# Phase 0 routing: the first PEER head's query projection and key scores split into two key halves across PE, ACT and DVE

A Trainium2 kernel in raw Bass, reviewed for correctness before it was run.

## The reference

~~~python
import jax, jax.numpy as jnp
from jax import lax
import numpy as np
D_MODEL = 1024
BATCH = 1
SEQ = 256
DEPTH = 2
N_A_LAYERS = DEPTH // 2
N_B_LAYERS = DEPTH - N_A_LAYERS
EPS = 1e-6
HG_EXPAND = 128
HG_HEADS = D_MODEL // HG_EXPAND
HG_DK = D_MODEL // HG_HEADS
HG_DV = D_MODEL // HG_HEADS
HG_CHUNK = 64
DIL_GROUPS = ((128, 1), (512, 4), (2048, 16))
N_GROUPS = len(DIL_GROUPS)
HEAD_DIM = 128
KV_PER_GROUP = 2
Q_PER_KV = 2
Q_WIDTH = N_GROUPS * KV_PER_GROUP * Q_PER_KV * HEAD_DIM
KV_WIDTH = N_GROUPS * KV_PER_GROUP * HEAD_DIM
ATT_OUT_WIDTH = KV_PER_GROUP * Q_PER_KV * HEAD_DIM
ROT_DIM = HEAD_DIM // 4
ROPE_THETA = 500000.0
Q_BLOCK = 128
PEER_HEADS = 8
PEER_TOPK = 16
N_KEYS = 128
N_EXPERTS = N_KEYS * N_KEYS
PEER_DKEY = 256
PEER_CHUNK = 128
kernel_name = "yoco_hgrn2_dilated_attn_peer"
def rmsnorm(x, g):
    xf = x.astype(jnp.float32)
    y = xf * lax.rsqrt(jnp.mean(xf * xf, axis=-1, keepdims=True) + EPS)
    return (y * g.astype(jnp.float32)).astype(x.dtype)
def rope_partial(x, pos):
    half = ROT_DIM // 2
    inv = ROPE_THETA ** (-jnp.arange(half, dtype=jnp.float32) * 2.0 / ROT_DIM)
    ang = pos.astype(jnp.float32)[:, None] * inv[None, :]
    ang = ang.reshape((1, pos.shape[0]) + (1,) * (x.ndim - 3) + (half,))
    cos, sin = jnp.cos(ang), jnp.sin(ang)
    xr = x[..., :ROT_DIM].astype(jnp.float32)
    x1, x2 = xr[..., :half], xr[..., half:]
    rot = jnp.concatenate([x1 * cos - x2 * sin, x2 * cos + x1 * sin], axis=-1)
    return jnp.concatenate([rot.astype(x.dtype), x[..., ROT_DIM:]], axis=-1)
def hgrn2_mixer(h, norm_g, w_in, lb, out_g, w_out):
    B, S, _ = h.shape
    nc = S // HG_CHUNK
    xn = rmsnorm(h, norm_g)
    q, fr, i, g = jnp.split(xn @ w_in, 4, axis=-1)
    q = jax.nn.silu(q.astype(jnp.float32))
    f = lb + (1.0 - lb) * jax.nn.sigmoid(fr.astype(jnp.float32))
    k = 1.0 - f
    logf = jnp.log(f)
    def to_chunks(t, d):
        return t.astype(jnp.float32).reshape(B, nc, HG_CHUNK, HG_HEADS, d).transpose(1, 0, 3, 2, 4)
    qc, kc, gc = to_chunks(q, HG_DK), to_chunks(k, HG_DK), to_chunks(logf, HG_DK)
    vc = to_chunks(i, HG_DV)
    causal = jnp.tril(jnp.ones((HG_CHUNK, HG_CHUNK), dtype=bool))
    def step(state, inp):
        qt, kt, vt, gt = inp
        b = jnp.cumsum(gt, axis=-2)
        inter = jnp.einsum('bhcd,bhde->bhce', qt * jnp.exp(b), state)
        diff = b[:, :, :, None, :] - b[:, :, None, :, :]
        decay = jnp.exp(jnp.where(causal[None, None, :, :, None], diff, -jnp.inf))
        scores = jnp.einsum('bhid,bhijd,bhjd->bhij', qt, decay, kt)
        intra = jnp.einsum('bhij,bhje->bhie', scores, vt)
        b_last = b[:, :, -1:, :]
        new_state = jnp.exp(b_last[:, :, 0, :])[..., None] * state + jnp.einsum(
            'bhjd,bhje->bhde', kt * jnp.exp(b_last - b), vt)
        return new_state, inter + intra
    s0 = jnp.zeros((B, HG_HEADS, HG_DK, HG_DV), jnp.float32)
    _, o = lax.scan(step, s0, (qc, kc, vc, gc))
    o = o.transpose(1, 0, 3, 2, 4).reshape(B, S, HG_HEADS, HG_DV)
    o = rmsnorm(o, out_g) * jax.nn.silu(g.astype(jnp.float32).reshape(B, S, HG_HEADS, HG_DV))
    return o.reshape(B, S, D_MODEL).astype(h.dtype) @ w_out
def shared_kv(h, kv_norm, w_kv, k_norm):
    B, S, _ = h.shape
    pos = jnp.arange(S)
    k, v = jnp.split(rmsnorm(h, kv_norm) @ w_kv, 2, axis=-1)
    k = k.reshape(B, S, N_GROUPS, KV_PER_GROUP, HEAD_DIM)
    v = v.reshape(B, S, N_GROUPS, KV_PER_GROUP, HEAD_DIM)
    k = rope_partial(rmsnorm(k, k_norm), pos)
    return k, v
def dilated_attention(h, k, v, norm_g, w_q, q_norm, w_o):
    B, S, _ = h.shape
    pos = jnp.arange(S)
    q = (rmsnorm(h, norm_g) @ w_q).reshape(B, S, N_GROUPS, KV_PER_GROUP, Q_PER_KV, HEAD_DIM)
    q = rope_partial(rmsnorm(q, q_norm), pos)
    scale = HEAD_DIM ** -0.5
    def block(s0):
        t = s0 + jnp.arange(Q_BLOCK)
        qb = lax.dynamic_slice_in_dim(q, s0, Q_BLOCK, axis=1)
        outs, lses = [], []
        for gi, (w, d) in enumerate(DIL_GROUPS):
            m = jnp.arange(w // d + 1)
            idx = t[:, None] - d * m[None, :]
            valid = idx >= 0
            idxc = jnp.maximum(idx, 0)
            kg = jnp.take(k[:, :, gi], idxc, axis=1)
            vg = jnp.take(v[:, :, gi], idxc, axis=1)
            s = jnp.einsum('bqkrd,bqmkd->bqkrm', qb[:, :, gi], kg).astype(jnp.float32) * scale
            s = jnp.where(valid[None, :, None, None, :], s, -jnp.inf)
            lse = jax.nn.logsumexp(s, axis=-1)
            p = jnp.exp(s - lse[..., None])
            o = jnp.einsum('bqkrm,bqmkd->bqkrd', p.astype(vg.dtype), vg)
            outs.append(o.astype(jnp.float32))
            lses.append(lse)
        alpha = jax.nn.softmax(jnp.stack(lses, axis=0), axis=0)
        comb = jnp.sum(alpha[..., None] * jnp.stack(outs, axis=0), axis=0)
        return comb.astype(h.dtype)
    starts = jnp.arange(S // Q_BLOCK) * Q_BLOCK
    o = lax.map(block, starts)
    o = jnp.moveaxis(o, 0, 1).reshape(B, S, ATT_OUT_WIDTH)
    return o @ w_o
def peer(h, norm_g, w_q, sub_keys, u, v):
    B, S, D = h.shape
    T = B * S
    half = PEER_DKEY // 2
    xn = rmsnorm(h, norm_g).reshape(T, D)
    q = (xn @ w_q).reshape(T, PEER_HEADS, PEER_DKEY)
    s1 = jnp.einsum('thd,nd->thn', q[..., :half], sub_keys[0]).astype(jnp.float32)
    s2 = jnp.einsum('thd,nd->thn', q[..., half:], sub_keys[1]).astype(jnp.float32)
    v1, i1 = lax.top_k(s1, PEER_TOPK)
    v2, i2 = lax.top_k(s2, PEER_TOPK)
    cand = (v1[..., :, None] + v2[..., None, :]).reshape(T, PEER_HEADS, PEER_TOPK * PEER_TOPK)
    cs, ci = lax.top_k(cand, PEER_TOPK)
    e1 = jnp.take_along_axis(i1, ci // PEER_TOPK, axis=-1)
    e2 = jnp.take_along_axis(i2, ci % PEER_TOPK, axis=-1)
    experts = (e1 * N_KEYS + e2).reshape(T, PEER_HEADS * PEER_TOPK)
    gates = jax.nn.softmax(cs, axis=-1).reshape(T, PEER_HEADS * PEER_TOPK)
    def chunk(args):
        xc, ec, gc = args
        uc = jnp.take(u, ec, axis=0)
        z = jnp.einsum('td,ted->te', xc, uc).astype(jnp.float32)
        act = jax.nn.gelu(z) * gc
        vc = jnp.take(v, ec, axis=0)
        return jnp.einsum('te,ted->td', act.astype(vc.dtype), vc)
    nch = T // PEER_CHUNK
    out = lax.map(chunk, (xn.reshape(nch, PEER_CHUNK, D),
                          experts.reshape(nch, PEER_CHUNK, -1),
                          gates.reshape(nch, PEER_CHUNK, -1)))
    return out.reshape(B, S, D).astype(h.dtype)
def setup_inputs(seed: int = 0) -> dict:
    key = jax.random.key(seed)
    ks = jax.random.split(key, 20)
    nrm = jax.random.normal
    D = D_MODEL
    return {
        "x": nrm(ks[0], (BATCH, SEQ, D), jnp.float32),
        "hgrn_norm": 1.0 + 0.02 * nrm(ks[1], (N_A_LAYERS, D), jnp.float32),
        "hgrn_w_in": nrm(ks[2], (N_A_LAYERS, D, 4 * D), jnp.float32) * D ** -0.5,
        "hgrn_lb_logits": 0.1 * nrm(ks[3], (N_A_LAYERS + 1, D), jnp.float32),
        "hgrn_out_norm": 1.0 + 0.02 * nrm(ks[4], (N_A_LAYERS, HG_DV), jnp.float32),
        "hgrn_w_out": nrm(ks[5], (N_A_LAYERS, D, D), jnp.float32) * D ** -0.5,
        "kv_norm": 1.0 + 0.02 * nrm(ks[6], (D,), jnp.float32),
        "w_kv": nrm(ks[7], (D, 2 * KV_WIDTH), jnp.float32) * D ** -0.5,
        "k_norm": 1.0 + 0.02 * nrm(ks[8], (HEAD_DIM,), jnp.float32),
        "attn_norm": 1.0 + 0.02 * nrm(ks[9], (N_B_LAYERS, D), jnp.float32),
        "w_q": nrm(ks[10], (N_B_LAYERS, D, Q_WIDTH), jnp.float32) * D ** -0.5,
        "q_norm": 1.0 + 0.02 * nrm(ks[11], (N_B_LAYERS, HEAD_DIM), jnp.float32),
        "w_o": nrm(ks[12], (N_B_LAYERS, ATT_OUT_WIDTH, D), jnp.float32) * ATT_OUT_WIDTH ** -0.5,
        "ffn_norm": 1.0 + 0.02 * nrm(ks[13], (DEPTH, D), jnp.float32),
        "peer_w_q": nrm(ks[14], (DEPTH, D, PEER_HEADS * PEER_DKEY), jnp.float32) * D ** -0.5,
        "peer_sub_keys": nrm(ks[15], (DEPTH, 2, N_KEYS, PEER_DKEY // 2), jnp.float32) * (PEER_DKEY // 2) ** -0.5,
        "peer_u": nrm(ks[16], (DEPTH, N_EXPERTS, D), jnp.float32) * D ** -0.5,
        "peer_v": nrm(ks[17], (DEPTH, N_EXPERTS, D), jnp.float32) * PEER_HEADS ** -0.5,
    }
def reference(x, hgrn_norm, hgrn_w_in, hgrn_lb_logits, hgrn_out_norm, hgrn_w_out,
              kv_norm, w_kv, k_norm, attn_norm, w_q, q_norm, w_o,
              ffn_norm, peer_w_q, peer_sub_keys, peer_u, peer_v):
    lbs = jnp.cumsum(jax.nn.softmax(hgrn_lb_logits.astype(jnp.float32), axis=0), axis=0)
    h = x
    k_sh, v_sh = None, None
    for layer in range(DEPTH):
        if layer < N_A_LAYERS:
            h = h + hgrn2_mixer(h, hgrn_norm[layer], hgrn_w_in[layer], lbs[layer],
                                hgrn_out_norm[layer], hgrn_w_out[layer]).astype(h.dtype)
        else:
            if layer == N_A_LAYERS:
                k_sh, v_sh = shared_kv(h, kv_norm, w_kv, k_norm)
            j = layer - N_A_LAYERS
            h = h + dilated_attention(h, k_sh, v_sh, attn_norm[j], w_q[j],
                                      q_norm[j], w_o[j]).astype(h.dtype)
        h = h + peer(h, ffn_norm[layer], peer_w_q[layer], peer_sub_keys[layer],
                     peer_u[layer], peer_v[layer]).astype(h.dtype)
    return h
_drawn_inputs = setup_inputs
def setup_inputs(seed=0):
    import zlib
    import numpy as np
    out = dict(_drawn_inputs(seed))
    spreads = {}
    factors = {'kv_norm': 5.058, 'k_norm': 6.104, 'attn_norm': 7.297, 'q_norm': 6.089}
    for name, (base, spread) in spreads.items():
        noise = np.random.default_rng([zlib.crc32(name.encode()), seed]).standard_normal(out[name].shape)
        drawn = base * np.exp(spread * noise) if base else spread * noise
        out[name] = __import__('jax').numpy.asarray(drawn.astype(out[name].dtype))
    for name, factor in factors.items():
        out[name] = (out[name] * factor).astype(out[name].dtype)
    return out
~~~

## The kernel before

This version passed the check below.

Parts that the change does not touch are left out, as marked.

~~~python
import concourse.bass as bass
from concourse import mybir
from contextlib import ExitStack
F32 = mybir.dt.float32
U32 = mybir.dt.uint32
U8 = mybir.dt.uint8
ALU = mybir.AluOpType
ACT = mybir.ActivationFunctionType
AX = mybir.AxisListType
P = 128
D = 1024
KT_D = D // P
TILES = 2
EPS = 1e-6
HG_HEADS = D // P
LEVELS = 7
ORDER = (0, LEVELS, *range(1, LEVELS))
HALF = P // 2
HD = 128
N_GROUPS, KV_PER_GROUP, Q_PER_KV = 3, 2, 2
NQH = N_GROUPS * KV_PER_GROUP * Q_PER_KV
NKH = N_GROUPS * KV_PER_GROUP
NJH = KV_PER_GROUP * Q_PER_KV
HALF_ROT = HD // 8
HEADS = 8
TOPK = 16
PART = 2
PARTS = ((0, 1), (1, 1), (2, 2), (4, 2), (6, 2))
N_KEYS = 128
N_EXPERTS = N_KEYS * N_KEYS
PHASES = 4
RING = 8
GROUPS = TOPK // RING
ROUNDS = HEADS * GROUPS
SLOTS = HEADS * TOPK
WRING = 4
CHUNK = 2048
PACK = 2
TOK = P // PACK
GELU_CUBE = 0.044715
GELU_SCALE = 0.7978845608028654
LOWEST = -3.0e38
EARLY, LATER, LATE = 3, 7, 3
ROW_LINKS = 4
PIECES = (((0, 512, 2, 0), (512, 256, 1, 512), (768, 256, 1, 0)), ((0, 512, 1, 0), (512, 512, 1, 512)))
RSQRT_SEED = float(0x5F3759DF)
W_IN, W_OUT, W_KV, W_Q, W_O, W_P0, W_P1, W_END = 0, 16, 20, 26, 32, 34, 42, 50
LAYER_ROWS = ((*range(W_IN, W_KV), *range(W_P0, W_P1)), (*range(W_KV, W_P0), *range(W_P1, W_END)))
LENT, AHEAD = 7, 3
LENT_FIRST = W_KV
LENT_OF = (RING // 2, LENT - RING // 2)
# ... lines 52 to 68 left out
CHUNKS, HOMES, RINGED, KEPT = place_chunks()
GAIN_ROWS = 5
ROW_HG, ROW_KV, ROW_ATT, ROW_F0, ROW_F1 = range(GAIN_ROWS)
GAIN_HG = GAIN_KV = 0
GAIN_F0 = GAIN_F1 = 1
GAIN_ATT = 2
PLANS = {
# ... lines 76 to 96 left out
class Count:
    def __init__(self):
# ... lines 99 to 103 left out
        self.met = {}
    def next(self, name, n=1):
        self.met[name] = self.met.get(name, 0) + n
        return self.met[name]
def build(nc, x_d, wall_d, gains_d, lb_d, headg_d, rope_d, amask_d, lmask_d, ident_d, iota_d, skt_d,
          u_d, v_d, out_d):
    ctx = ExitStack()
    with ctx:
        def sb(name, shape, dt=F32):
            return ctx.enter_context(nc.sbuf_tensor(name, shape, dt))
        def sem(name):
            return ctx.enter_context(nc.semaphore(name))
# ... lines 116 to 185 left out
        def pb(name, width):
            return ctx.enter_context(nc.psum_tensor(name, [P, width], F32))
# ... lines 188 to 195 left out
        gain_in = sem("gain_in")
        w_in = [sem(f"w_in{r}") for r in range(WRING)]
        lent_in = [sem("lent_in_u"), sem("lent_in_v")]
        lent_free = sem("lent_free")
        ahead_in = sem("ahead_in")
        arena_free = sem("arena_free")
        kept_in = sem("kept_in")
        w_used = sem("w_used")
        bank_read = sem("bank_read")
        u_in = [sem(f"u_in{r}") for r in range(RING)]
        v_in = [sem(f"v_in{r}") for r in range(RING)]
# ... lines 207 to 210 left out
        ez_ready = sem("ez_ready")
        act_ready = sem("act_ready")
        diag_ready = sem("diag_ready")
        acc_done = sem("acc_done")
        stack_ready = sem("stack_ready")
        tokens_ready = sem("tokens_ready")
        acc_read = sem("acc_read")
        dve_rows = sem("dve_rows")
        dve_side = sem("dve_side")
        act_side = sem("act_side")
        to_transpose = sem("to_transpose")
        transposed = sem("transposed")
        transposes_read = sem("transposes_read")
        argument = sem("argument")
        value = sem("value")
        projected = sem("projected")
        operands = sem("operands")
        pair_full = sem("pair_full")
        pair_read = sem("pair_read")
        state_full = sem("state_full")
        state_read = sem("state_read")
        probs_ready = sem("probs_ready")
        pv_done = sem("pv_done")
        scored = sem("scored")
        cleared = sem("cleared")
        factor_ready = sem("factor_ready")
        mixed = sem("mixed")
        stored = sem("stored")
        PHASE_OF = [(0, 0), (0, 1), (1, 0), (1, 1)]
        block = ctx.enter_context(nc.Block())
        def half(c):
            return slice(c * TOK, (c + 1) * TOK)
        def turned(a, phase, p):
            lo, heads = PARTS[p]
            first = phase % 2 * SLOTS + lo * TOPK
            return a[:, first:first + heads * TOPK].rearrange("p (n q c) -> p n q c", n=heads, c=PACK)
        def by_slot(a, heads):
            return a[:, 0:heads, :].rearrange("p n (q s) -> p n q s", s=PACK)
        def run(rows_of, mixer, route):
            def side(phase):
                yield from mixer(phase)
                yield from route(phase)
            parts = {}
            for parts[0] in side(0):
                pass
            for phase in range(PHASES):
                following = side(phase + 1) if phase + 1 < PHASES else iter(())
                plan = PLANS[phase]
                for done, kinds in enumerate(plan):
                    rows_of(phase, done, done + 1)
                    for kind in kinds:
                        if kind == "R":
                            next(parts[phase])
                        else:
                            parts[phase + 1] = next(following)
                if len(plan) < ROUNDS:
                    rows_of(phase, len(plan), ROUNDS - GROUPS)
                    rows_of(phase, ROUNDS - GROUPS, ROUNDS)
                assert next(following, None) is None and next(parts[phase], None) is None
        @block.sync
        def _(sp):
            def gain(n, row):
                return gains[:, n, :], gains_d[row:row + 1, :].to_broadcast([P, D])
            sp.dma_start(h[:, 0, :], x_d[0]).then_inc(x_in, 16)
            for dst, src in (gain(GAIN_HG, ROW_HG), (ident[:, :], ident_d), (lbl[:, :, :], lb_d)):
                sp.dma_start(dst, src).then_inc(consts_in, 16)
            sp.sem_inc(w_used, WRING)
            def load(n):
                src = wall_d[CHUNKS[n]]
                kind, at = HOMES[n]
                if kind == "ring":
                    if at >= WRING:
                        sp.wait_ge(w_used, WRING + RINGED[at - WRING] + 1)
                    sp.dma_start(w_ring[:, at % WRING, :], src).then_inc(w_in[at % WRING], 16)
                elif kind == "lent":
                    sp.dma_start(lent[at], src).then_inc(lent_in[2 * at // RING], 16)
                elif kind == "ahead":
                    sp.dma_start(ahead[at], src).then_inc(ahead_in, 16)
                elif n in KEPT[0::2]:
                    if n > KEPT[0]:
                        sp.wait_ge(w_used, WRING + KEPT[1] + 1)
                    sp.dma_start(kept[:, :], src).then_inc(kept_in, 16)
            def stream(first, count):
# ... lines 294 to 296 left out
            for dst, src in ((on, lmask_d), (headg[:, :, :], headg_d), gain(GAIN_F0, ROW_F0), (skt[:, :, :, :], skt_d),
                             (iota[:, :], iota_d), (h[:, 1, :], x_d[1]), gain(GAIN_ATT, ROW_ATT)):
                sp.dma_start(dst, src).then_inc(later_in, 16)
            stream(WRING, W_OUT - WRING)
            stream(LENT_FIRST, RING // 2)
# ... lines 302 to 354 left out
        def _(dve):
            V = nc.vector
# ... lines 357 to 362 left out
            def wait_next(sem, n=1):
                dve.wait_ge(sem, count.next(sem.name, n))
            def over(ap, n):
                return ap.unsqueeze(2).to_broadcast([ap.shape[0], ap.shape[1], n])
# ... lines 367 to 383 left out
            def head_rsqrt(src, n):
                link(V.tensor_reduce(ms[:, 0:n], src.rearrange("p (n e) -> p n e", n=n), AX.X, ALU.add))
                rsqrt(n, HD)
            def scale_gain(t, gain, dst, scale):
                link(V.scalar_tensor_tensor(out=dst, in0=h[:, t, :], scalar=scale, in1=gains[:, gain, :],
                                            op0=ALU.mult, op1=ALU.mult))
# ... lines 390 to 414 left out
            def hgrn(t):
# ... lines 416 to 430 left out
                if t == 0:
                    dve.wait_ge(later_in, 16 * LATER)
                    link(V.tensor_reduce(stack[:, :], ident[:, :].rearrange("p (c m) -> p m c", c=PACK), AX.X, ALU.add))
                    dve.sem_inc(stack_ready, 1)
                    link(V.tensor_copy(lmask[:, :, :].rearrange("p l t -> p (l t)"), on))
                wait_next(projected)
                for n in range(HG_HEADS):
                    c = slice(n * P, (n + 1) * P)
# ... lines 439 to 462 left out
                yield
                wait_next(projected)
                gate_by(qT, ke)
                dve.sem_inc(operands, 1)
# ... lines 467 to 498 left out
                def gates(c):
# ... lines 500 to 502 left out
                    link(tt(g3, g3, headg[:, 0:1, :].to_broadcast([P, HG_HEADS // 2, HD]), ALU.mult))
                wait_next(projected, 2)
                gates(0)
                if t == 0:
# ... lines 507 to 519 left out
                for c in range(2):
                    if c == 1:
                        wait_next(projected)
                        gates(1)
                    for n in range(4 * c, 4 * c + 4):
# ... lines 525 to 552 left out
            def attention(t):
# ... lines 554 to 563 left out
                yield
                wait_next(projected)
                norm_heads(ks, NKH, 1)
                rotate(ks, NKH, t)
                dve.sem_inc(to_transpose, 1)
                count.transposes += 1
                yield
                wait_next(projected)
                norm_heads(qs, NQH, 2)
                rotate(qs, NQH, t)
# ... lines 574 to 577 left out
                mask = amask[:, 0:3 * P] if t == 0 else amask[:, 3 * P:9 * P]
                o = bank[(count.banks + 6) % 2]
                for j in range(NJH + 1):
                    if j > 0:
                        wait_next(pv_done)
                        link(V.reciprocal(rt[:, j:j + 1], den[:, j - 1:j]))
                        link(V.tensor_scalar(oat[:, (j - 1) * HD:j * HD], o[:, (j - 1) * HD:j * HD], rt[:, j:j + 1], None,
                                             ALU.mult))
                    if j < NJH:
                        from_pe()
                        count.pairs += 1
                        link(V.scalar_tensor_tensor(out=pr[:, 0:3 * nk], in0=scp[:, 0:3 * nk], scalar=HD ** -0.5,
                                                    in1=mask, op0=ALU.mult, op1=ALU.add))
                        pair_is_read()
                        link(V.tensor_reduce(nmx[:, j:j + 1], pr[:, 0:3 * nk], AX.X, ALU.max, negate=True))
                        ask()
                        yield
                count.transposes += NJH + 1
                dve.sem_inc(bank_read, 1)
                dve.sem_inc(to_transpose, 1)
                yield
                count.chunks += 12
                count.banks += 7
            def each(ops, of):
                for op in ops:
                    for m in of:
                        (link if op is ops[-1] and m is of[-1] else tick)(op(m))
            def key_part(p):
                lo, heads = PARTS[p]
                if p < 3:
                    wait_next(projected)
                pairs = [(n, a) for n in range(heads) for a in range(2)]
                sc = lambda m: s_all[:, lo + m[0], m[1], :]
                first = lambda a, m: a[:, m[0], m[1], 0:8]
                last = lambda a, m: a[:, m[0], m[1], 8:16]
                each([lambda m: V.max(first(tv, m), sc(m))], pairs)
                each([lambda m: V.max_index(first(ti, m), first(tv, m), sc(m)),
                      lambda m: V.match_replace(sc(m), first(tv, m), sc(m), LOWEST)], pairs)
                each([lambda m: V.max(last(tv, m), sc(m))], pairs)
                each([lambda m: V.max_index(last(ti, m), last(tv, m), sc(m))], pairs)
                for n in range(heads):
                    tick(tt(cand[:, n, :].rearrange("p (a b) -> p a b", a=TOPK), over(tv[:, n, 0, :], TOPK),
                            tv[:, n, 1:2, :].to_broadcast([P, TOPK, TOPK]), ALU.add))
                link(V.tensor_copy(tif[:, 0:heads, :, :], ti[:, 0:heads, :, :]))
            def pair_part(phase, p):
                layer, t = PHASE_OF[phase]
                lo, heads = PARTS[p]
                dve.wait_ge(transposed, count.normed)
                hot_n = hot[:, 0:2 * heads * TOPK, :]
                each([lambda n: V.max(cs[:, n, 0:8], cand[:, n, :])], range(heads))
                each([lambda n: V.max_index(ci[:, n, 0:8], cs[:, n, 0:8], cand[:, n, :]),
                      lambda n: V.match_replace(cand[:, n, :], cs[:, n, 0:8], cand[:, n, :], LOWEST)], range(heads))
                each([lambda n: V.max(cs[:, n, 8:16], cand[:, n, :])], range(heads))
                g3 = gate[:, 0:heads, :]
                tick(tt(g3, cs[:, 0:heads, :], cs[:, 0:heads, 0:1].to_broadcast([P, heads, TOPK]), ALU.subtract))
                each([lambda n: V.max_index(ci[:, n, 8:16], cs[:, n, 8:16], cand[:, n, :])], range(heads))
                ask()
                tick(V.tensor_scalar(ab[:, 0:heads, 0, :], ci[:, 0:heads, :], 4, None, ALU.logical_shift_right))
                link(V.tensor_scalar(ab[:, 0:heads, 1, :], ci[:, 0:heads, :], TOPK - 1, None, ALU.bitwise_and))
                link(V.tensor_copy(abf[:, 0:heads, :, :], ab[:, 0:heads, :, :]))
                link(tt(hot_n, over(abf[:, 0:heads, :, :].rearrange("p n a k -> p (n a k)"), TOPK),
                        iota[:, :].unsqueeze(1).to_broadcast([P, 2 * heads * TOPK, TOPK]), ALU.is_equal))
                h4 = hot_n.rearrange("p (m k) n -> p m k n", k=TOPK)
                link(tt(h4, h4, tif[:, 0:heads, :, :].rearrange("p n a k -> p (n a) k").unsqueeze(2)
                        .to_broadcast([P, 2 * heads, TOPK, TOPK]), ALU.mult))
                link(V.tensor_reduce(ef[:, 0:heads, :, :].rearrange("p n a k -> p (n a k)"), hot_n, AX.X, ALU.add))
                link(V.scalar_tensor_tensor(out=en[:, 0:heads, :], in0=ef[:, 0:heads, 0, :], scalar=float(N_KEYS),
                                            in1=ef[:, 0:heads, 1, :],
                                            op0=ALU.mult, op1=ALU.add))
                for c in range(PACK):
                    for n in range(PACK):
                        V.tensor_scalar(turned(idx_all, phase, p)[half(n), :, :, c], by_slot(en, heads)[half(c), :, :, n],
                                        float(layer * N_EXPERTS), None, ALU.add).then_inc(idx_ready, heads)
            def gate_part(phase, p):
                lo, heads = PARTS[p]
# ... lines 653 to 661 left out
                                                   in1=over(gsum[half(c), 0:heads], TOPK // PACK), op0=ALU.mult, op1=ALU.mult))
            def route(phase):
                layer, t = PHASE_OF[phase]
                if phase == TILES:
                    dve.wait_ge(gain_in, 16)
                for first, width, of, _ in PIECES[layer]:
                    s = slice(first, first + width)
                    count.chunks += of
                    dve.wait_ge(w_used, WRING + count.chunks)
                    hc = h[:, t, s]
                    link(tt(hc, hc, bank[count.banks % 2][:, 0:width], ALU.add))
                    dve.sem_inc(bank_read, 1)
                    count.banks += 1
                    link(tt(xp[:, s], hc, gains[:, (GAIN_F0, GAIN_F1)[layer], s], ALU.mult))
                    count.transposes += 1
                    dve.sem_inc(to_transpose, 1)
                count.normed = count.transposes
                dve.sem_inc(mixed, 1)
                token_rsqrt(t)
                link(V.tensor_copy(xr[:, t:t + 1], rs[:, 0:1]))
                dve.sem_inc(factor_ready, 1)
                yield
                count.chunks += 8
                count.banks += 10
                key_part(0)
                pair_part(phase, 0)
                yield
                gate_part(phase, 0)
                key_part(1)
                pair_part(phase, 1)
                yield rest(phase)
            def rest(phase):
                gate_part(phase, 1)
                for p in range(2, len(PARTS)):
                    key_part(p)
                    yield
                    pair_part(phase, p)
                    gate_part(phase, p)
                    yield
            def mixer(phase):
                layer, t = PHASE_OF[phase]
                return (attention if layer else hgrn)(t)
            def gather(phase, lo, hi):
                layer, t = PHASE_OF[phase]
                first = phase * ROUNDS + lo
                def round_of(i, n):
                    at = lambda per, value: value if i is None else i * (GROUPS * per) + value
                    g = (lo + n) % GROUPS
                    c = slice(g * RING, (g + 1) * RING)
# ... lines 711 to 749 left out
        def _(act):
            A = nc.scalar
# ... lines 752 to 754 left out
            def wait_next(sem, n=1):
                act.wait_ge(sem, count.next(sem.name, n))
            def give(out, in_, func, **more):
                wait_next(argument)
# ... lines 759 to 766 left out
            def take_width(dst):
                take_transposes(*((dst[:, 4 * c:4 * c + 4, :].rearrange("p n t -> p (n t)"), tr[:, c * 512:(c + 1) * 512])
                                  for c in range(2)))
            def take_bank(chunks, *moves):
                count.chunks += chunks
                act.wait_ge(w_used, WRING + count.chunks)
                source = bank[count.banks % 2]
                for n, (dst, first, width, func, scale) in enumerate(moves):
# ... lines 775 to 778 left out
            def hgrn(t):
# ... lines 780 to 814 left out
                if t > 0:
                    give(eT, bT, ACT.Exp)
                act.wait_ge(pair_full, count.next(pair_full.name, LEVELS + 2))
                link(A.activation(qT[:, 512:D], scp[:, 512:D], ACT.Square))
                act.sem_inc(value, 1)
# ... lines 820 to 837 left out
            def attention(t):
# ... lines 839 to 850 left out
                for c in range(1, 3):
                    take_bank(2, (qs[:, c * 512:(c + 1) * 512], 0, 512, ACT.Copy, 1.0))
                act.sem_inc(projected, 1)
                take_transposes((keyT[:, 0:4, tokens], t3[:, 0:4, :]), (keyT[:, 4:6, tokens], t3[:, 4:6, :]))
                yield
# ... lines 856 to 860 left out
                for j in range(NJH):
# ... lines 862 to 867 left out
                    yield
                count.banks += 1
                take_transposes((xT[:, 0:4, :].rearrange("p n t -> p (n t)"), tr[:, 0:512]))
                count.chunks += 2
                count.banks += 2
                yield
            def route_part(p):
                g = gate[:, 0:PARTS[p][1], :].rearrange("p n k -> p (n k)")
                give(g, g, ACT.Exp)
            def rest(phase):
                for p in range(2, len(PARTS)):
                    yield
                    route_part(p)
                    yield
            def route(phase):
                layer, t = PHASE_OF[phase]
                def queries(c):
                    take_bank(2, (qpT[layer][:, 4 * c:4 * c + 4, :].rearrange("p n t -> p (n t)"), 0, 512, ACT.Copy, 1.0))
                def scores(c):
                    wait_next(scored)
                    act.wait_ge(factor_ready, phase + 1)
                    link(A.activation(s_all[:, 2 * c:2 * c + 2, :, :].rearrange("p n a k -> p (n a k)"),
                                      bank[count.banks % 2][:, :], ACT.Copy, scale=xr[:, t:t + 1]))
                    act.sem_inc(bank_read, 1)
                    count.banks += 1
                def head(n):
                    take_bank(1, (qpT[layer][:, 2 * n:2 * n + 2, :].rearrange("p n t -> p (n t)"), 0, 256, ACT.Copy, 1.0))
                    wait_next(scored)
                    act.wait_ge(factor_ready, phase + 1)
                    link(A.activation(s_all[:, n, :, :].rearrange("p a k -> p (a k)"),
                                      bank[count.banks % 2][:, 0:256], ACT.Copy, scale=xr[:, t:t + 1]))
                    act.sem_inc(bank_read, 1)
                    count.banks += 1
                    act.sem_inc(projected, 1)
                for first, width, _, at in PIECES[layer]:
                    take_transposes((xT[:, first // P:(first + width) // P, :].rearrange("p n t -> p (n t)"),
                                     tr[:, at:at + width]))
                head(0)
                head(1)
                if phase == 0:
                    tokens(phase)
                yield
                route_part(0)
                queries(1)
                queries(2)
                scores(1)
                scores(2)
                yield
                route_part(1)
                queries(3)
                scores(3)
                act.sem_inc(projected, 1)
                yield rest(phase)
            def mixer(phase):
                layer, t = PHASE_OF[phase]
                return (attention if layer else hgrn)(t)
            def tokens(phase):
                t = PHASE_OF[phase][1]
                act.wait_ge(factor_ready, phase + 1)
                for c in range(PACK):
                    for n in range(PACK):
                        A.activation(xrep[half(n), c, :], xp[half(c), :], ACT.Copy, scale=xr[half(c), t:t + 1])\
                            .then_inc(tokens_ready, 1)
            def gather(phase, lo, hi):
                first = phase * ROUNDS + lo
                def round_of(i, n):
                    at = lambda per, value: value if i is None else i * (GROUPS * per) + value
                    g = (lo + n) % GROUPS
                    c = slice(g * RING, (g + 1) * RING)
                    if phase == 0 and lo + n == 0:
                        act.wait_ge(stack_ready, 1)
                    if phase and lo + n == 0:
# ... lines 940 to 942 left out
                        act.wait_ge(acc_done, phase)
                        tick(A.activation(h[:, earlier, 0:512], acc[:, 0:512], ACT.Copy))
                        link(A.activation(h[:, earlier, 512:D], acc[:, 512:D], ACT.Copy))
                        act.sem_inc(acc_read, 1)
                    act.wait_ge(zi_ready, at(1, first + n + 1))
                    A.activation(ez[:, c], zi[:, c], ACT.Tanh, scale=GELU_SCALE).then_inc(ez_ready, 1)
                    act.wait_ge(act_ready, at(1, first + n + 1))
                    for r in range(RING):
                        act.wait_ge(v_used, at(RING, (first + n) * RING + r + 2))
                        A.activation(diag[:, r, :], stack[:, :], ACT.Copy,
                                     scale=act_w[:, g * RING + r:g * RING + r + 1]).then_inc(diag_ready, 1)
                if hi - lo > GROUPS:
                    with act.Fori(0, (hi - lo) // GROUPS) as i:
# ... lines 956 to 966 left out
        def _(pe):
            M = nc.tensor.matmul
            count = Count()
            def wait_next(sem, n=1):
                pe.wait_ge(sem, count.next(sem.name, n))
            def transpose(blocks):
                if count.transposes:
                    pe.wait_ge(transposes_read, count.transposes)
                if count.pairs:
                    pe.wait_ge(pair_read, count.pairs)
                for n, src in enumerate(blocks):
                    ins = nc.tensor.transpose(tr[:, n * P:(n + 1) * P], src, ident[:, :])
                ins.then_inc(transposed, 1)
                count.transposes += 1
            def transpose_new(blocks):
                wait_next(to_transpose)
                transpose(blocks)
            def transpose_part(blocks, n, at, pairs=None):
                wait_next(to_transpose)
                pe.wait_ge(transposes_read, count.transposes - min(n, 1))
                if n == 0:
                    pe.wait_ge(pair_read, count.pairs if pairs is None else pairs)
                for m, src in enumerate(blocks):
                    ins = nc.tensor.transpose(tr[:, at + m * P:at + (m + 1) * P], src, ident[:, :])
                ins.then_inc(transposed, 1)
                count.transposes += 1
            def width(a):
                return [a[:, n * P:(n + 1) * P] for n in range(KT_D)]
            def take_turn():
                if count.banks >= 2:
                    pe.wait_ge(bank_read, count.banks - 1)
                count.banks += 1
                return bank[(count.banks - 1) % 2]
            def next_chunk():
                n = count.chunks
                count.chunks += 1
                kind, at = HOMES[n]
                if kind == "ring":
                    pe.wait_ge(w_in[at % WRING], 16 * (at // WRING + 1))
                    return w_ring[:, at % WRING, :]
                if kind == "lent":
# ... lines 1008 to 1014 left out
            def project_chunk(out, c):
                w = next_chunk().rearrange("p (k n) -> p k n", k=KT_D)
                for k in range(KT_D):
                    ins = M(out[:, c * 256:(c + 1) * 256], xT[:, k, :], w[:, k, :], start=k == 0, stop=k == KT_D - 1)
                ins.then_inc(w_used, 1)
            def lent_read(chunks):
                pe.wait_ge(w_used, WRING + LENT_FIRST + chunks)
                pe.sem_inc(lent_free, 1)
            def project(turns, across, by_half=False):
                pe.wait_ge(transposes_read, count.transposes - (1 if by_half else 0))
                for _ in range(turns):
                    out = take_turn()
                    for c in range(2):
# ... lines 1028 to 1037 left out
                        else:
                            for k in range(KT_D):
                                ins = M(out[:, c * 256:(c + 1) * 256], xT[:, k, :], w[:, k, :], start=k == 0,
                                        stop=k == KT_D - 1)
                        ins.then_inc(w_used, 1)
            def hgrn(t):
                def scores(n):
                    level = ORDER[n]
                    wait_next(operands)
                    if count.pairs >= 2:
                        pe.wait_ge(pair_read, count.pairs - 1)
                    pair = (scp, tr)[count.pairs % 2]
                    count.pairs += 1
# ... lines 1051 to 1081 left out
                wait_next(operands)
                pe.wait_ge(pair_read, count.pairs)
                wait_next(projected, 3)
                for n in range(HG_HEADS):
                    s = slice(n * P, (n + 1) * P)
# ... lines 1087 to 1092 left out
                if t == 0:
                    wait_next(to_transpose)
                    pe.wait_ge(transposes_read, count.transposes)
                    pe.wait_ge(pair_read, count.pairs - 1)
                    for n in range(HG_HEADS):
                        ins = nc.tensor.transpose(tr[:, n * P:(n + 1) * P], ke[:, n * P:(n + 1) * P], ident[:, :])
# ... lines 1099 to 1112 left out
                for k in range(KT_D):
                    if k % 4 == 0:
                        pe.wait_ge(transposes_read, count.transposes - 1 + k // 4)
                    ins = M(out[:, 0:256], xT[:, k, :], w[:, k, :], start=k == 0, stop=k == KT_D - 1)
                ins.then_inc(w_used, 1)
                project_chunk(out, 1)
                for _ in range(2):
                    project_chunk(take_turn(), 0)
                yield
            def attention(t):
# ... lines 1123 to 1138 left out
                def score(j):
                    pe.wait_ge(pair_read, count.pairs)
                    for g in range(N_GROUPS):
                        ins = M(scp[:, g * nk:(g + 1) * nk], qhT[:, g * NJH + j, :],
# ... lines 1143 to 1162 left out
                for c in range(2):
                    out = take_turn()
                    w = next_chunk().rearrange("p (k n) -> p k n", k=4)
                    for k in range(4):
                        ins = M(out[:, :], xT[:, k, :], w[:, k, :], start=k == 0, stop=k == 3)
                    ins.then_inc(w_used, 1)
                yield
            def transpose_probs(blocks):
                pe.wait_ge(transposes_read, count.transposes)
                for n, src in enumerate(blocks):
                    ins = nc.tensor.transpose(tr[:, n * P:(n + 1) * P], src, ident[:, :])
                ins.then_inc(transposed, 1)
                count.transposes += 1
            def rest(phase):
                for p in range(2, len(PARTS)):
                    yield
                    yield
            def route(phase):
                layer, t = PHASE_OF[phase]
                for n, (first, width, _, at) in enumerate(PIECES[layer]):
                    transpose_part([xp[:, c:c + P] for c in range(first, first + width, P)], n, at)
                turn_of = {}
                def queries(c):
                    project(1, True)
                    turn_of[c] = count.banks
                def scores(c):
                    out = take_turn()
                    pe.wait_ge(bank_read, turn_of[c])
                    for b in range(4):
                        ins = M(out[:, b * P:(b + 1) * P], qpT[layer][:, 4 * c + b, :], skt[:, layer, b % 2, :], start=True,
                                stop=True)
                    ins.then_inc(scored, 1)
                def head(n):
                    pe.wait_ge(transposes_read, count.transposes)
                    out = take_turn()
                    w = next_chunk().rearrange("p (k n) -> p k n", k=KT_D)
                    for b in range(2):
                        for k in range(KT_D):
                            ins = M(out[:, b * P:(b + 1) * P], w[:, k, b * P:(b + 1) * P], xT[:, k, :], start=k == 0,
                                    stop=k == KT_D - 1)
                    ins.then_inc(w_used, 1)
                    turn = count.banks
                    if phase == 0:
                        pe.wait_ge(later_in, 16 * LATER)
                        if n == 1:
                            lent_read(1)
                    out = take_turn()
                    pe.wait_ge(bank_read, turn)
                    for b in range(2):
                        ins = M(out[:, b * P:(b + 1) * P], qpT[layer][:, 2 * n + b, :], skt[:, layer, b, :], start=True, stop=True)
                    ins.then_inc(scored, 1)
                head(0)
                head(1)
                yield
                queries(1)
                queries(2)
                scores(1)
                scores(2)
                yield
                queries(3)
                scores(3)
                count.next(projected.name, 3)
                yield rest(phase)
            def mixer(phase):
                layer, t = PHASE_OF[phase]
                return (attention if layer else hgrn)(t)
            level_buffers = ((qe, ke), (xn[:, :], raw))
            def gather(phase, lo, hi):
                layer, t = PHASE_OF[phase]
                first = phase * ROUNDS + lo
                halves = [slice(0, 512), slice(512, D)]
                def round_of(i, n):
                    at = lambda per, value: value if i is None else i * (GROUPS * per) + value
                    last = hi == ROUNDS and n == hi - lo - 1
                    for q in range(0, RING, PACK):
                        for s in halves:
                            for r in range(q, q + PACK):
                                if s is halves[0]:
                                    pe.wait_ge(diag_ready, at(RING, (first + n) * RING + r + 1))
                                    pe.wait_ge(v_in[r], at(16, 16 * (first + n + 1)))
                                ins = M(acc[half(r % PACK), s], diag[:, r, :], v_ring[:, r, s], start=False,
                                        stop=last and q + PACK == RING)
                                if s is halves[1]:
                                    ins.then_inc(v_used, 1)
                if lo == 0:
                    pe.wait_ge(mixed, phase + 1)
# ... lines 1249 to 1251 left out
                    for s in halves:
                        M(acc[:, s], ident[:, :], h[:, t, s], start=True, stop=False)
                if hi - lo > GROUPS:
                    with pe.Fori(0, (hi - lo) // GROUPS) as i:
# ... lines 1256 to 1265 left out
def kernel(**inputs):
# ... lines 1267 to 1270 left out
    get = {k: np.asarray(a) for k, a in inputs.items()}
    def chunks(w, rows):
        k, n = rows // P, CHUNK // (rows // P)
        return w.reshape(k, P, w.shape[1] // n, n).transpose(2, 1, 0, 3).reshape(-1, P, CHUNK)
# ... lines 1275 to 1303 left out
    for name, a in dict(
# ... lines 1305 to 1309 left out
        args.append(nc.dram_tensor(f"in_{name}", a.shape, mb.dt.from_np(a.dtype), kind="ExternalInput").ap())
    args.append(nc.dram_tensor("out_0", (TILES, P, D), mb.dt.float32, kind="ExternalOutput").ap())
# ... lines 1312 to 1315 left out
~~~

## The change

In phase 0 the first head's routing lies on the critical path, so the change handles its two key halves separately. PE projects the first query half, starts the second, slips the first half's key scores into the middle of it, and then finishes. ACT evacuates each half and its scores and signals `projected` per half, so DVE can start the top-k search over the first key set while the second is still being produced. Other phases keep the old `head(0)` path.

~~~diff
--- before.py
+++ after.py
@@ -231,8 +231,9 @@
         state_read = sem("state_read")
         probs_ready = sem("probs_ready")
         pv_done = sem("pv_done")
         scored = sem("scored")
+        query_half = sem("query_half")
         cleared = sem("cleared")
         factor_ready = sem("factor_ready")
         mixed = sem("mixed")
         stored = sem("stored")
@@ -601,21 +602,28 @@
             def each(ops, of):
                 for op in ops:
                     for m in of:
                         (link if op is ops[-1] and m is of[-1] else tick)(op(m))
-            def key_part(p):
+            def key_part(p, by_key=False):
                 lo, heads = PARTS[p]
                 if p < 3:
                     wait_next(projected)
                 pairs = [(n, a) for n in range(heads) for a in range(2)]
                 sc = lambda m: s_all[:, lo + m[0], m[1], :]
                 first = lambda a, m: a[:, m[0], m[1], 0:8]
                 last = lambda a, m: a[:, m[0], m[1], 8:16]
-                each([lambda m: V.max(first(tv, m), sc(m))], pairs)
-                each([lambda m: V.max_index(first(ti, m), first(tv, m), sc(m)),
-                      lambda m: V.match_replace(sc(m), first(tv, m), sc(m), LOWEST)], pairs)
-                each([lambda m: V.max(last(tv, m), sc(m))], pairs)
-                each([lambda m: V.max_index(last(ti, m), last(tv, m), sc(m))], pairs)
+                def search(pairs):
+                    each([lambda m: V.max(first(tv, m), sc(m))], pairs)
+                    each([lambda m: V.max_index(first(ti, m), first(tv, m), sc(m)),
+                          lambda m: V.match_replace(sc(m), first(tv, m), sc(m), LOWEST)], pairs)
+                    each([lambda m: V.max(last(tv, m), sc(m))], pairs)
+                    each([lambda m: V.max_index(last(ti, m), last(tv, m), sc(m))], pairs)
+                if by_key:
+                    search(pairs[0:1])
+                    wait_next(projected)
+                    search(pairs[1:2])
+                else:
+                    search(pairs)
                 for n in range(heads):
                     tick(tt(cand[:, n, :].rearrange("p (a b) -> p a b", a=TOPK), over(tv[:, n, 0, :], TOPK),
                             tv[:, n, 1:2, :].to_broadcast([P, TOPK, TOPK]), ALU.add))
                 link(V.tensor_copy(tif[:, 0:heads, :, :], ti[:, 0:heads, :, :]))
@@ -682,9 +690,9 @@
                 dve.sem_inc(factor_ready, 1)
                 yield
                 count.chunks += 8
                 count.banks += 10
-                key_part(0)
+                key_part(0, phase == 0)
                 pair_part(phase, 0)
                 yield
                 gate_part(phase, 0)
                 key_part(1)
@@ -889,8 +897,22 @@
                     link(A.activation(s_all[:, 2 * c:2 * c + 2, :, :].rearrange("p n a k -> p (n a k)"),
                                       bank[count.banks % 2][:, :], ACT.Copy, scale=xr[:, t:t + 1]))
                     act.sem_inc(bank_read, 1)
                     count.banks += 1
+                def key(b):
+                    if b == 1:
+                        count.chunks += 1
+                    act.wait_ge(query_half, b + 1)
+                    link(A.activation(qpT[layer][:, b, :], bank[count.banks % 2][:, 0:P], ACT.Copy))
+                    act.sem_inc(bank_read, 1)
+                    count.banks += 1
+                def key_scores(b):
+                    wait_next(scored)
+                    act.wait_ge(factor_ready, phase + 1)
+                    link(A.activation(s_all[:, 0, b, :], bank[count.banks % 2][:, 0:N_KEYS], ACT.Copy, scale=xr[:, t:t + 1]))
+                    act.sem_inc(bank_read, 1)
+                    count.banks += 1
+                    act.sem_inc(projected, 1)
                 def head(n):
                     take_bank(1, (qpT[layer][:, 2 * n:2 * n + 2, :].rearrange("p n t -> p (n t)"), 0, 256, ACT.Copy, 1.0))
                     wait_next(scored)
                     act.wait_ge(factor_ready, phase + 1)
@@ -901,9 +923,15 @@
                     act.sem_inc(projected, 1)
                 for first, width, _, at in PIECES[layer]:
                     take_transposes((xT[:, first // P:(first + width) // P, :].rearrange("p n t -> p (n t)"),
                                      tr[:, at:at + width]))
-                head(0)
+                if phase == 0:
+                    key(0)
+                    key_scores(0)
+                    key(1)
+                    key_scores(1)
+                else:
+                    head(0)
                 head(1)
                 if phase == 0:
                     tokens(phase)
                 yield
@@ -1191,8 +1219,30 @@
                     for b in range(4):
                         ins = M(out[:, b * P:(b + 1) * P], qpT[layer][:, 4 * c + b, :], skt[:, layer, b % 2, :], start=True,
                                 stop=True)
                     ins.then_inc(scored, 1)
+                def first_head():
+                    pe.wait_ge(transposes_read, count.transposes)
+                    w = next_chunk().rearrange("p (k n) -> p k n", k=KT_D)
+                    def query(b, out, tiles):
+                        for k in tiles:
+                            ins = M(out[:, 0:P], w[:, k, b * P:(b + 1) * P], xT[:, k, :], start=k == 0, stop=k == KT_D - 1)
+                        return ins
+                    def key(b, turn):
+                        out = take_turn()
+                        pe.wait_ge(bank_read, turn)
+                        M(out[:, 0:N_KEYS], qpT[layer][:, b, :], skt[:, layer, b, :], start=True, stop=True).then_inc(scored, 1)
+                    query(0, take_turn(), range(KT_D)).then_inc(query_half, 1)
+                    first = count.banks
+                    pe.wait_ge(later_in, 16 * LATER)
+                    out = take_turn()
+                    query(1, out, range(KT_D // 2))
+                    key(0, first)
+                    ins = query(1, out, range(KT_D // 2, KT_D))
+                    ins.then_inc(w_used, 1)
+                    pe.wait_ge(w_used, WRING + count.chunks)
+                    pe.sem_inc(query_half, 1)
+                    key(1, first + 2)
                 def head(n):
                     pe.wait_ge(transposes_read, count.transposes)
                     out = take_turn()
                     w = next_chunk().rearrange("p (k n) -> p k n", k=KT_D)
@@ -1210,9 +1260,12 @@
                     pe.wait_ge(bank_read, turn)
                     for b in range(2):
                         ins = M(out[:, b * P:(b + 1) * P], qpT[layer][:, 2 * n + b, :], skt[:, layer, b, :], start=True, stop=True)
                     ins.then_inc(scored, 1)
-                head(0)
+                if phase == 0:
+                    first_head()
+                else:
+                    head(0)
                 head(1)
                 yield
                 queries(1)
                 queries(2)
@@ -1220,9 +1273,9 @@
                 scores(2)
                 yield
                 queries(3)
                 scores(3)
-                count.next(projected.name, 3)
+                count.next(projected.name, 4 if phase == 0 else 3)
                 yield rest(phase)
             def mixer(phase):
                 layer, t = PHASE_OF[phase]
                 return (attention if layer else hgrn)(t)
~~~

## The check

The check is the build for the chip, then a run in the instruction-level simulator with its race detector on. The run must end, and the outputs must be finite and agree with the reference within bounds. The ways it can end:

A. it passes
B. a data race: two accesses to the same memory (SBUF, PSUM or DRAM) that nothing orders, a PSUM bank conflict among them
C. a semaphore race: a wait that different increments can meet, or an increment or clear that is not ordered with a wait and can change what the wait sees
D. deadlock or hang: instructions wait on each other for ever, whether the build finds the cycle, the simulator stops, or the run times out
E. NaN or inf turns up in an output or on the way
F. wrong values: finite, but they differ from the reference by more than the check allows
G. a read of memory that was never written or still holds another tile's data, or an access out of bounds
H. the build refuses the kernel: no space, an operand or instruction that the hardware rules do not allow, or a check of the builder such as low-precision accumulation
I. the chip stops the program with an error

## The review, before the run

**PSUM bank rotation, the riskiest part.** Both engines find a bank by parity. PE's `take_turn()` returns `bank[(count.banks - 1) % 2]` after its increment, and ACT reads `bank[count.banks % 2]`. The two agree only if ACT consumes turns in the order PE takes them. The old `head(0)` satisfied this, so both counts have the same parity on entry. Call the entry value b.

PE's turns in `first_head`:
- Turn b: `query(0, take_turn(), range(KT_D))`, bank b%2.
- Turn b+1: `out = take_turn()` for `query(1, ...)`, the other bank.
- Turn b+2: `key(0, first)`, bank b%2 again.
- Turn b+3: `key(1, first + 2)`, the other bank.

ACT's order is `key(0)`, `key_scores(0)`, `key(1)`, `key_scores(1)`, each adding one to `count.banks`:
- `key(0)` reads bank b%2, which holds query 0. Correct.
- `key_scores(0)` reads bank (b+1)%2. The key-0 scores are in b%2; this bank holds the half-accumulated query 1.
- `key(1)` reads bank b%2, which holds key-0 scores rather than query 1.
- `key_scores(1)` reads bank (b+3)%2. The bank is right, but its scores come from a wrong `qpT[layer][:, 1, :]`.

The middle two reads are swapped, because PE takes query 1's turn before key 0's.

**What orders the misplaced read.** `key_scores(0)` waits for `scored`, which the key-0 matmul raises. Right after that matmul PE issues `query(1, out, range(KT_D // 2, KT_D))`, four more accumulating matmuls into columns 0:P of bank (b+1)%2. ACT reads columns 0:N_KEYS of that same bank after the same `scored`. PE waits for no ACT read before the second half, and ACT waits for no signal of its end. `query_half` reaches 2 only afterwards, and `key_scores(0)` does not wait on it.

So a PE write and an ACT read of the same bytes are unordered. The Trainium skill's "PSUM — Partial Sum Buffer" page says this pairing on one bank and quadrant is also a collision. The values would be wrong too, but the race detector should object at this access first.

**Semaphore counts.**
- `bank_read`: PE waits for b+1 before key 0 and b+3 before key 1. ACT supplies b+1, b+2, b+3, b+4, so there is no deadlock. The counts follow the intended read order; the bank indices do not.
- `projected`: ACT gives 2 for the first head, 1 for head 1 and 1 at the end. DVE waits twice in `key_part(0, True)`, then once each for parts 1 and 2. PE advances by 4. These agree.
- `query_half`: matmul completion gives 1. The second increment follows `pe.wait_ge(w_used, WRING + count.chunks)`, so it cannot arrive early.
- `scored`: two increments, two waits.
- DVE still adds 10 banks where phase 0 now uses 12. DVE uses that count for parity only, so this is harmless.
- `count.chunks` on ACT advances once, in `key(1)`, matching the one chunk consumed.

**Other checks.**
- Accumulating query 1 across the key-0 matmul is safe: the groups use different banks, so key 0's `start=True` does not clear query 1's written-bits.
- `xT` is guarded by `transposes_read`, and `skt` by `later_in` before the first key matmul.
- `qpT` half 0 is written before `bank_read` reaches b+1, and half 1 before b+3.
- DVE searches `s_all[:, 0, 0, :]` while ACT writes `s_all[:, 0, 1, :]`; they are disjoint. The candidate sum follows both searches.
- Shapes fit: 128 columns each, `N_KEYS` equal to P. No unwritten PSUM is read, since the first half of query 1 already covers columns 0:P.

**Least trusted place:** `bank[count.banks % 2]` in ACT's `key_scores(0)`, against PE's second half of query 1.

Chances: A 3%, B 86%, C 2%, D 1%, E 1%, F 5%, G 1%, H 1%, I 0%.

Forecast: B.

## The result

The version failed with a data race.

~~~text
PsumBankConflict: PSUM bank conflict (core 0): Activation READ(bank0) and the earlier PE WRITE(bank0) both use PSUM bank 2, partitions 0-31, and nothing orders them: the earlier instruction is PE instruction #351 and engine Activation is only synchronized with PE instructions through #349. Two engines may not access one 2048-byte PSUM bank within the same 32-partition quadrant at the same time, reads included and whether or not their bytes overlap (here partitions 0-127 on PE and 0-127 on Activation): the bank is one single-ported RAM per partition and the hardware does not arbitrate. On trn2 the NEFF runs to completion and NRT reports TRAINIUM_NC_ERROR_TYPE_PSUM_COLLISION (NRT_EXEC_COMPLETED_WITH_ERR, code 1004), a colliding read can return corrupted data and a colliding Activation or DVE write is mostly dropped; measured for every pairing of a PE write, an Activation read or write and a DVE read or write in one block, clean across quadrants and across banks. Order the two with a semaphore wait, or put them on different banks. (neuron-cc's scheduler fences such pairs, in a pass concourse does not run; Tile serializes the accesses to each PSUM bank.)
Prior Instruction I-10827 :  PE Matmult out=[dt.float32@bank0_set:[[512, 128], [1, 128]]] in=[dt.float32@xT_set+640:[[1024, 128], [1, 128]], dt.float32@u_ring_set+1408:[[8192, 128], [1, 128]]] start_tensor_calc=False stop_tensor_calc=False tile_size=(128, 128) tile_position=(0, 0) 
Current Instruction I-8555 : ACT Activation wait:S[factor_ready]>=1 out=[dt.float32@arena_set+8192:[[12288, 128], [1, 128]]] in=[dt.float32@bank0_set:[[512, 128], [1, 128]], 0, dt.float32@xr_set:[[2, 128], [1, 1]], 0] func=ActivationFunctionType.Copy  update:S[act_side]++1
~~~

## The repair

A later version passed the same check. Against the failing version:

~~~diff
--- before.py
+++ after.py
@@ -896,45 +896,44 @@
                     act.wait_ge(factor_ready, phase + 1)
                     link(A.activation(s_all[:, 2 * c:2 * c + 2, :, :].rearrange("p n a k -> p (n a k)"),
                                       bank[count.banks % 2][:, :], ACT.Copy, scale=xr[:, t:t + 1]))
                     act.sem_inc(bank_read, 1)
                     count.banks += 1
                 def key(b):
                     if b == 1:
                         count.chunks += 1
                     act.wait_ge(query_half, b + 1)
-                    link(A.activation(qpT[layer][:, b, :], bank[count.banks % 2][:, 0:P], ACT.Copy))
+                    link(A.activation(qpT[layer][:, b, :], bank[(count.banks + b) % 2][:, 0:P], ACT.Copy))
                     act.sem_inc(bank_read, 1)
-                    count.banks += 1
                 def key_scores(b):
                     wait_next(scored)
                     act.wait_ge(factor_ready, phase + 1)
-                    link(A.activation(s_all[:, 0, b, :], bank[count.banks % 2][:, 0:N_KEYS], ACT.Copy, scale=xr[:, t:t + 1]))
+                    link(A.activation(s_all[:, 0, b, :], bank[(count.banks + b) % 2][:, 0:N_KEYS], ACT.Copy, scale=xr[:, t:t + 1]))
                     act.sem_inc(bank_read, 1)
-                    count.banks += 1
                     act.sem_inc(projected, 1)
                 def head(n):
                     take_bank(1, (qpT[layer][:, 2 * n:2 * n + 2, :].rearrange("p n t -> p (n t)"), 0, 256, ACT.Copy, 1.0))
                     wait_next(scored)
                     act.wait_ge(factor_ready, phase + 1)
                     link(A.activation(s_all[:, n, :, :].rearrange("p a k -> p (a k)"),
                                       bank[count.banks % 2][:, 0:256], ACT.Copy, scale=xr[:, t:t + 1]))
                     act.sem_inc(bank_read, 1)
                     count.banks += 1
                     act.sem_inc(projected, 1)
                 for first, width, _, at in PIECES[layer]:
                     take_transposes((xT[:, first // P:(first + width) // P, :].rearrange("p n t -> p (n t)"),
                                      tr[:, at:at + width]))
                 if phase == 0:
                     key(0)
                     key_scores(0)
                     key(1)
                     key_scores(1)
+                    count.banks += 4
                 else:
                     head(0)
                 head(1)
                 if phase == 0:
                     tokens(phase)
                 yield
                 route_part(0)
                 queries(1)
                 queries(2)
~~~

## Which parts matter

Each of these was run through the same check:

- only the part of the repair at lines 905 to 907 (from `link(A.activation(qpT[layer][:, b, :], bank[count.banks % 2][:, 0:P], `) of the failing version: gave wrong values ("output 0 (1, 256, 1024): relative error 3.360e-01 (under 2e-2 is asked for); farthest at (0, 1, 171): -13.572664260864258 for 4.74965763092041")
- only the part of the repair at lines 911 to 913 (from `link(A.activation(s_all[:, 0, b, :], bank[count.banks % 2][:, 0:N_KEYS`) of the failing version: failed with a data race, as before
- only the part of the repair at lines 932 to 932 (from `else:`) of the failing version: failed with a data race, as before
- the repair without its part at lines 905 to 907 (from `link(A.activation(qpT[layer][:, b, :], bank[count.banks % 2][:, 0:P], `) of the failing version: failed with a data race, as before
- the repair without its part at lines 911 to 913 (from `link(A.activation(s_all[:, 0, b, :], bank[count.banks % 2][:, 0:N_KEYS`) of the failing version: gave wrong values ("output 0 (1, 256, 1024): relative error 3.360e-01 (under 2e-2 is asked for); farthest at (0, 1, 171): -13.572664260864258 for 4.74965763092041")
- the repair without its part at lines 932 to 932 (from `else:`) of the failing version: passed the check

## Why

The fault is a mismatch between two rotations through the same two PSUM banks. PE takes a bank with `take_turn()`, which returns `bank[(count.banks - 1) % 2]` after its increment. ACT reads `bank[count.banks % 2]` and adds one after each read. A read finds its bank when its place in ACT's order has the same parity as the turn that PE took for that data; reading in the order of PE's turns gives this.

Let b be the turn count on entry to `first_head`. PE takes its turns in this order:
- b: query 0, by `query(0, take_turn(), range(KT_D))`.
- b+1: query 1, by the `out = take_turn()` ahead of `query(1, out, range(KT_D // 2))`.
- b+2: key-0 scores, on the same bank as query 0.
- b+3: key-1 scores, on the same bank as query 1.

ACT calls `key(0)`, `key_scores(0)`, `key(1)`, `key_scores(1)` with counts b, b+1, b+2, b+3. Its second read therefore lands on query 1's bank instead of the key-0 scores. Its third lands on the key-0 scores instead of query 1. The first and fourth reads have the right parity.

The second read is the one reported. `key_scores(0)` waits for `scored`, which the key-0 matmul raises. PE then issues `query(1, out, range(KT_D // 2, KT_D))` into the bank ACT is reading, with no wait between.

The message fits. The PE operands are `xT_set+640`, which is 5 × 128, and `u_ring_set+1408`, which is 5 × 256 + 128. That is k = 5 of query half b = 1, in the second half of the accumulation. It is neither first nor last, so both flags are False. ACT is synchronized through #349. If nothing else counts between them, #350 is k = 4 and #349 is the key-0 matmul.

The repair computes `bank[(count.banks + b) % 2]` and drops the per-call increments. Both reads of half 0 then use bank b, and both reads of half 1 use bank b+1. This cures the fault: ACT reads the bank that its semaphore covers.

The runs of parts follow from the same arithmetic:
- Lines 905–907 alone: `key(0)` no longer advances the count, so `key_scores(0)` reads bank b and the race goes. It then advances the count, so `key(1)` reads (b+1+1) % 2, the key-0 scores. That read is ordered but wrong, and the run gave wrong values.
- Lines 911–913 alone: `key(0)` still advances the count, so `key_scores(0)` still reads bank b+1. The race stays.
- The repair without either part gives the corresponding failure, race or wrong values.
- Line 932, `count.banks += 4`, is not needed. Four is even, ACT uses the count only for parity in the lines shown, and the repair passed without it. By itself it left the race.

Of the repair's three parts, the two that edit the reads are therefore both needed, and together they are enough to pass the check. The added `query_half` semaphore, the `bank_read` waits, the four `projected` counts and DVE's split search are untouched by the repair, which passes, so none of them had to change.

The evidence does not settle why the report names the k = 5 matmul and not the k = 4 one. It also does not separate the `+ b` from the dropped increment inside each part. Swapping PE's turns instead of ACT's reads was not run.

## On a chip

Yes, it would do harm: the Trainium skill's "PSUM — Partial Sum Buffer" page records that a TensorE write and a ScalarE read on one bank and quadrant at the same time raise `PSUM_COLLISION`, with status 1004 and mostly wrong data for the reader. Even if the accesses missed each other in time, the code makes ACT copy the wrong bank twice, so the routing scores would be wrong. No run on a chip is shown.

## The review in hindsight

The review was right in both letter and mechanism. The deciding step was listing PE's four turns beside ACT's four reads with one entry count b, which exposed that query 1's turn is taken before key 0's. It then asked what `scored` covers. It found `query(1, out, range(KT_D // 2, KT_D))` issued after that increment into the bank being read, and the message names one of its four matmuls.

Its remark that the values would be wrong too is supported by the run of lines 905–907 alone, where only the read in `key(1)` stays misplaced. It also noticed that the `bank_read` counts were sound while the bank indices were not, and the repair bears that out by leaving every semaphore alone. Its statement that DVE's 10 banks against 12 is harmless agrees with the repaired version, which leaves that line alone and passes. No real flaw stands out.

## What to carry to other kernels

When a change interleaves work on banks that two engines pick by separate counters, write the producer's order of turns beside the consumer's order of reads and compare the bank index of every entry. Correct semaphore totals do not show that the right bank is read. If a producer opens an accumulation, does other work and then finishes it, check that no consumer released in between touches that bank. Removing the reported race may leave a second misplaced read that is ordered and merely wrong, as the run of one part alone showed.
